# A change to a kernel

A Trainium2 kernel in raw Bass. Each change is traced through the code before it is run; then its result is given, and at the end why.

## The inputs

From the reference program:

~~~python
D_MODEL = 1024
BATCH = 1
SEQ = 512
DEPTH = 1
GRID_W = 64
CTX_LEN = 256
N_MIXERS = 4
N_MOD = 6
EPS = 1e-6
FFN_HIDDEN = -(-8 * D_MODEL // (3 * 256)) * 256
GLA_HEADS = 4
GLA_QK = D_MODEL // 2
GLA_VD = D_MODEL
GLA_DK = GLA_QK // GLA_HEADS
GLA_DV = GLA_VD // GLA_HEADS
GLA_RANK = 16
GLA_GATE_NORM = 16.0
GLA_CHUNK = 64
GLA_IN = 2 * GLA_QK + GLA_VD + D_MODEL + 2 * GLA_RANK
HY_SHORT = 3
HY_BANDS = 16
HY_EMB = 1 + 2 * HY_BANDS
HY_FILTER_DIM = 64
HY_DECAY_TARGET = 1e-2
HY_FAST_DECAY = 0.3
HY_SLOW_DECAY = 1.5
ML_HEADS = 4
ML_INNER = 2 * D_MODEL
ML_DH = ML_INNER // ML_HEADS
ML_BLOCK = 4
ML_NBLOCKS = ML_INNER // ML_BLOCK
ML_CONV = 3
ML_CHUNK = 64
S5_GROUP = 16
S5_GROUPS = D_MODEL // S5_GROUP
S5_STATE = 64
S5_DT_MIN = 1e-3
S5_DT_MAX = 1e-1
N_GLA = (DEPTH + 3) // N_MIXERS
N_HY = (DEPTH + 2) // N_MIXERS
N_ML = (DEPTH + 1) // N_MIXERS
N_S5 = DEPTH // N_MIXERS
MIX_WIDTH = D_MODEL
POOL_WIDTH = MIX_WIDTH // 2
POOL_WINDOWS = (2, 4, 8, 16)
RET_HEADS = 4
def setup_inputs(seed=0):
    out = dict(first_inputs(seed))
    for name, value in second_inputs(seed + 1).items():
        if name != "x":
            out[name + "_2"] = value
    return out
def setup_inputs(seed=0):
    import zlib
    import numpy as np
    out = dict(_drawn_inputs(seed))
    spreads = {}
    factors = {'gla_norm_g': 5.065,
     'ffn1_norm_2': 3.046,
     'pool_scale_2': 2.761,
     'ret_norm_2': 4.333,
     'ffn2_norm_2': 3.824}
    for name, (base, spread) in spreads.items():
        noise = np.random.default_rng([zlib.crc32(name.encode()), seed]).standard_normal(out[name].shape)
        drawn = base * np.exp(spread * noise) if base else spread * noise
        out[name] = jnp.asarray(drawn.astype(out[name].dtype))
    for name, factor in factors.items():
        out[name] = (out[name] * factor).astype(out[name].dtype)
    return out
~~~

## The kernel

This version passes the check below. Parts that the changes do not touch are left out, as marked.

~~~python
from contextlib import ExitStack, contextmanager
import numpy as np
import concourse.bass as bass
from concourse import mybir
ALU = mybir.AluOpType
ACT = mybir.ActivationFunctionType
F32 = mybir.dt.float32
F32R = mybir.dt.float32r
U32 = mybir.dt.uint32
P = 128
D = 1024
T = 512
TC = 256
KD = D // P
# ... lines 15 to 17 left out
CPU = UC // P
UNIT = KD * UC
EPS = 1e-6
# ... lines 21 to 28 left out
PAIRS = T // P
HR = 4
RCH = T // P
# ... lines 32 to 35 left out
for _name, _w in (("c", 2 * KD), ("mod_b", 6 * KD), ("norm_g", 4 * KD), ("b_gate", 2 * HG), ("gla_g", 2),
                  ("ffn1_g", KD), ("mix_g", KD), ("pool_scale", 4), ("ret_g", 4), ("ffn2_g", KD),
                  ("final_g", KD)):
    COLS[_name] = _n
    _n += _w
# ... lines 41 to 46 stand in the diff
    def __init__(self, eng):
        self.eng, self.n, self.i, self.per = eng, {}, None, {}
    def expect(self, sem, more=1):
        self.n[sem] = self.n.get(sem, 0) + more
    def has(self, sem):
        return self.n.get(sem, 0) > 0
    def now(self, sem, back=0):
        value = self.n.get(sem, 0) - back
        assert value > 0, str(sem)
        if self.i is not None and self.per.get(sem, 0):
            value = self.i * self.per[sem] + value
        return value
    def next(self, sem, more=1):
        self.expect(sem, more)
        return self.now(sem)
    def upto(self, sem, value):
        self.n[sem] = max(value, self.n.get(sem, 0))
        return self.now(sem)
    @contextmanager
    def loop(self, turns, per):
        start = dict(self.n)
        with self.eng.Fori(0, turns) as i:
            self.i, self.per = i, per
            yield i
            self.i = None
        for sem, n in self.n.items():
            grown = n - start.get(sem, 0)
            assert grown == per.get(sem, 0), (str(sem), grown, per.get(sem, 0))
            self.n[sem] = start.get(sem, 0) + turns * grown
        self.per = {}
def build(nc, a):
    with ExitStack() as ctx:
# ... lines 79 to 95 left out
        KB = 1024
        base = nc.sbuf_base
# ... lines 98 to 107 left out
        a_hi = place("a_hi", [P, KD, T], F32R, act_at)
        a_lo = place("a_lo", [P, KD, T], F32R, act_at + 16 * KB)
# ... lines 110 to 142 left out
        m_hi = place("m_hi", [P, KD, T], F32R, big)
        m_lo = place("m_lo", [P, KD, T], F32R, big + 16 * KB)
# ... lines 145 to 147 left out
        gr = place("gr", [P, HR, T], F32, big + 56 * KB)
# ... lines 149 to 155 left out
        ret_sq_t = [place(f"ret_sq_t{s}", [P, T], F32, big + (64 + 2 * s) * KB) for s in range(2)]
        tmp = [place(f"tmp{s}", [P, T]) for s in range(4)]
        col4 = place("col4", [P, 16])
        root4 = place("root4", [P, 16])
# ... lines 160 to 176 left out
        ident = place("ident", [P, P])
# ... lines 178 to 182 left out
        roots = place("roots", [P, T], F32, reset_at)
        bank = [ctx.enter_context(nc.psum_tensor(f"bank{b}", [P, T], F32)) for b in range(8)]
        ready = [sem(f"bank_ready{b}") for b in range(8)]
        free = [sem(f"bank_free{b}") for b in range(8)]
        raw_loaded = [sem(f"raw_loaded{s}") for s in range(2)]
        hi_done = [sem(f"weight_hi_done{s}") for s in range(2)]
        lo_done = [sem(f"weight_lo_done{s}") for s in range(2)]
        unit_used = [sem(f"unit_used{s}") for s in range(2)]
# ... lines 191 to 206 left out
        var_done, root_done, diag_done = sem("mean_square_done"), sem("inverse_root_done"), sem("diagonal_done")
        y_squared, sum_step = sem("y_squared"), sem("square_sum_step")
        y_scaled, x_added = sem("y_scaled"), sem("x_added")
        scaled, norm_hi, norm_lo = sem("norm_scaled"), sem("norm_hi_done"), sem("norm_lo_done")
        silu_done, prod_done, gate_hi, gated = sem("silu_done"), sem("product_done"), sem("gated_hi_done"), sem("gated_done")
        chunk_done, sq_done = sem("chunk_done"), sem("chunk_squared")
        pair_out = [sem(f"column_pair_out{j}") for j in range(2)]
        gate_scaled, up_scaled = sem("gate_scaled"), sem("up_scaled")
        roots_spread, roots_copied = sem("norm_roots_spread"), sem("norm_roots_copied")
        pool_step, ret_sums_done = sem("pool_step"), sem("retention_sums_done")
        pool_squared, gate_out = sem("pool_squared"), sem("retention_gate_scaled")
# ... lines 218 to 229 left out
        u_copied, pooled, mixed_hi, mixed_lo = sem("pool_input_copied"), sem("pooled_done"), sem("mixed_hi_done"), sem("mixed_lo_done")
        roped, ret_in, ret_scores = sem("rotated"), sem("retention_operand_done"), sem("retention_scores_done")
        ktok_done, r_state, v_copied = sem("key_turned"), sem("retention_state_done"), sem("v_copied")
        gate_silu, ret_sq = sem("gate_silu_done"), sem("retention_squared")
        sums_ready, roots_ready = sem("square_sums_ready"), sem("roots_spread")
# ... lines 235 to 238 left out
        silu_in, up_ready, out_ready = sem("ffn_gate_ready"), sem("ffn_up_ready"), sem("ffn_out_ready")
        proj_ready, pool_mapped, mix_out = sem("projection_ready"), sem("pool_mapped"), sem("mix_out_ready")
# ... lines 241 to 244 left out
        def col(name, j=0, n=1):
            return cols[:, COLS[name] + j:COLS[name] + j + n]
# ... lines 247 to 252 left out
        def _(sp):
# ... lines 254 to 294 left out
            def ffn(w_in, w_out):
                both = {x[s]: 1 for x in (hi_done, lo_done) for s in range(2)}
                for n in range(3):
                    load(n % 2, w_in[n])
                with cnt.loop(F // UC - 2, both) as i:
                    for n in (3, 4):
                        load(n % 2, w_in[bass.ds(i * 2 + n, 1)].rearrange("u p w -> p (u w)"))
                load(1, w_in[2 * F // UC - 1])
                with cnt.loop(D // UC, {x: 2 for x in both}) as i:
                    for j, (k0, k1) in enumerate(OUT_PARTS):
                        src = w_out[bass.ds(i, 1), :, k0 * UC:k1 * UC].rearrange("u p w -> p (u w)")
                        load(j % 2, src, (k1 - k0) * UC)
# ... lines 307 to 391 left out
        def _(pe):
            cnt = Counts(pe)
            filled = [False] * 8
# ... lines 395 to 398 left out
            def mm(out, lhs, rhs, first, last):
                return pe.matmul(out, lhs, rhs, start=first, stop=last, skip_group_check=True)
            def mm3(out, lhs, rhs, first, last):
                mm(out, lhs[0], rhs[0], first, False)
                mm(out, lhs[0], rhs[1], False, False)
                return mm(out, lhs[1], rhs[0], False, last)
            def weights(s, k, c):
                return w_hi[s][:, k, c * P:(c + 1) * P], w_lo[s][:, k, c * P:(c + 1) * P]
            def mod_map(g):
                pe.wait_ge(mod_used, 2 * g + 2)
                for j in range(4):
                    m = mm(bank[7][:, 4 * g + j:4 * g + j + 1], mod_sum[g % 2][:, j * P:(j + 1) * P], ones[:, 0:1], True, True)
                m.then_inc(mod_mapped, 1)
            def unit(s, banks, acts, by_chunk=None, says=None, roots_to=None):
                pe.wait_ge(lo_done[s], cnt.next(lo_done[s]))
                for b in banks:
                    take(b)
                order = [(k, c) for k in range(KD) for c in range(CPU)] if by_chunk else \
                        [(k, c) for c in range(CPU) for k in range(KD)]
# ... lines 418 to 428 stand in the diff
                    if roots_to is not None and order.index((k, c)) == KD - 1:
                        broadcast(roots_to, T, tmp[3], roots_spread)
            def token_sums(b, col0, src, n, first, last):
                for j in range(n // P):
                    m = mm(bank[b][:, col0 + j:col0 + j + 1], src[:, j * P:(j + 1) * P], ones[:, 0:1], first and j == 0, last)
                return m
            def broadcast(b, n, diag, says=roots_ready):
                pe.wait_ge(diag_done, cnt.next(diag_done))
                mm(bank[b][:, 0:n], ones[:], diag[:, 0:n], True, True).then_inc(says, 1)
            def stats_summed(b):
                token_sums(b, 0, sq_sum, T, True, True).then_inc(sums_ready, 1)
# ... lines 440 to 685 left out
            def term_sums(n):
                pe.wait_ge(y_terms, 14 * n + 13)
                token_sums(6, 0, dec_k[0], T, True, True).then_inc(sums_ready, 1)
                pe.wait_ge(y_terms, 14 * n + 14)
                token_sums(5, 0, dec_k[1], T, True, True)
                pe.wait_ge(sum_step, cnt.next(sum_step, KD))
                token_sums(5, PAIRS, dec_k[2], T, True, True).then_inc(sums_ready, 1)
                spread_roots(7, 0)
            def first_pair(roots_at=None):
                pe.wait_ge(lo_done[0], cnt.next(lo_done[0]))
                for u, k in PAIR_ORDER:
                    if (u, k) == (1, 0):
                        pe.wait_ge(lo_done[1], cnt.next(lo_done[1]))
                    if u == 0:
                        pe.wait_ge(norm_lo, cnt.next(norm_lo))
                    for c in range(CPU):
                        m = mm3(bank[2 * u + c][:], weights(u, k, c), (a_hi[:, k], a_lo[:, k]), k == 0, k == KD - 1)
                        if k == KD - 1:
                            m.then_inc((silu_in, up_ready)[u], 1)
                    if (u, k) == roots_at:
                        spread_roots(4, 2 * PAIRS, roots_spread)
# ... lines 707 to 713 stand in the diff
                        pe.wait_ge(gate_free, cnt.now(gate_free))
                    if first and pair:
                        if cnt.has(up_free):
                            pe.wait_ge(up_free, cnt.now(up_free))
                        first_pair((0, 5) if scaled else None)
                        cnt.expect(gate_free, CPU)
                        cnt.expect(up_free, CPU)
                        if scaled:
                            cnt.expect(gated, CPU)
                        return
                    unit(0, (0, 1), (a_hi, a_lo), norm_lo if first else None, silu_in)
                    cnt.expect(gate_free, CPU)
                    if first and scaled:
                        pe.wait_ge(sum_step, cnt.next(sum_step, KD))
# ... lines 728 to 733 stand in the diff
                        cnt.expect(gated, CPU)
                    filled[0] = filled[1] = filled[2] = filled[3] = False
                def out_body():
                    for j in range(2):
                        pe.wait_ge(pair_out[j], cnt.now(pair_out[j]))
                        for q, (k0, k1) in enumerate(OUT_PARTS):
                            s = q % 2
                            pe.wait_ge(lo_done[s], cnt.next(lo_done[s]))
                            if k1 == KF:
                                pe.wait_ge(gated, cnt.now(gated))
                            for c in range(CPU):
                                b = 4 + 2 * j + c
                                for k in range(k0, k1):
                                    m = mm3(bank[b][:], weights(s, k - k0, c), (g_hi[:, k], g_lo[:, k]), k == 0, k == KF - 1)
                                if k1 == KF:
                                    m.then_inc(out_ready, 1)
                            if k1 < KF:
                                m.then_inc(unit_used[s], 1)
                        cnt.expect(pair_out[j])
# ... lines 753 to 764 left out
            def x_summed():
                pe.wait_ge(sum_step, cnt.next(sum_step, KD))
                stats_summed(6)
# ... lines 768 to 796 left out
            def pool_map(g):
                pe.wait_ge(pooled, cnt.next(pooled))
                if g:
                    pe.wait_ge(mixed_lo, cnt.upto(mixed_lo, g))
                mm(bank[6][:], pool_w[:, g], pool_u[g][:], True, True).then_inc(pool_mapped, 1)
            def ret_scores_of(h):
                pe.wait_ge(ret_in, cnt.next(ret_in, 2))
                if h:
                    pe.wait_ge(ret_scores, cnt.upto(ret_scores, h))
                for t in range(RCH):
                    s = slice(t * P, (t + 1) * P)
                    m = mm(bank[4][:, s], kr[:, h, s], qr[:, h, s], True, True)
                m.then_inc(ret_scored, 1)
                if h:
                    pe.wait_ge(ktok_done, cnt.upto(ktok_done, h))
                for t in range(RCH):
                    m = pe.transpose(bank[5][:, t * P:(t + 1) * P], ret_k[h % 2][:, t * P:(t + 1) * P], ident[:])
                m.then_inc(ret_keys, 1)
            def ret_states_of(h):
                pe.wait_ge(ktok_done, cnt.upto(ktok_done, h + 1))
                if h:
                    pe.wait_ge(r_state, cnt.upto(r_state, 3 * h))
                for t in range(RCH - 1):
                    m = mm(bank[7][:, t * P:(t + 1) * P], ret_kt[h % 2][:, t * P:(t + 1) * P], vr[:, t, h * P:(h + 1) * P], True, True)
                m.then_inc(ret_kv, 1)
            def ret_out_of(h):
                b = h % 2
                if h >= 2:
                    pe.wait_ge(ret_o, cnt.upto(ret_o, h - 1))
                pe.wait_ge(ret_scores, cnt.upto(ret_scores, h + 1))
                for t in range(RCH):
                    s = slice(t * P, (t + 1) * P)
                    mm(bank[b][:, s], vr[:, t, h * P:(h + 1) * P], ret_p[h % 2][:, s], t == 0, False)
                for t in range(1, RCH):
                    s = slice(t * P, (t + 1) * P)
                    pe.wait_ge(r_state, cnt.upto(r_state, 3 * h + t))
                    m = mm(bank[b][:, s], rstate[:, h % 2, t - 1], ret_q[h % 2][:, s], False, t == RCH - 1)
# ... lines 834 to 881 stand in the diff
            cnt = Counts(act)
            def split_hi(s):
                act.wait_ge(raw_loaded[s], cnt.next(raw_loaded[s], 16))
                nc.scalar.activation(flat(w_hi[s]), flat(w_raw[s]), ACT.Copy).then_inc(hi_done[s], 1)
            def stream_squares(src, n, chunks, pair=0):
                for m in chunks:
# ... lines 888 to 891 left out
                    nc.scalar.activation(tmp[pair + m % 2][:, 0:n], src[:, m], ACT.Square).then_inc(sq_streamed, 1)
                if KD - 1 in chunks:
                    cnt.expect(streamed_sum, 2)
            def norm_his(dst, n, shift=None, chunks=range(KD)):
                for m in chunks:
                    act.wait_ge(scaled, cnt.next(scaled))
# ... lines 898 to 1051 left out
            def y_parts(n, m, b, done):
# ... lines 1053 to 1056 left out
                nc.scalar.activation((tmp[0] if m else dec_k[0])[:], bank[b][:], ACT.Square).then_inc(done, 1)
                act.wait_ge(y_gained, KD * n + m + 1)
                if m >= 2:
                    act.wait_ge(sum_step, KD * n + m)
                nc.scalar.activation((tmp[2] if m else dec_k[2])[:], y[:, m], ACT.Square).then_inc(y_squared, 1)
            for n in range(4):
                for c in range(CPU):
                    m = CPU * n + c
                    b = (2, 3, 0, 1)[m % 4]
                    act.wait_ge(ready[b], cnt.next(ready[b]))
# ... lines 1067 to 1081 stand in the diff
                    if first and pair:
                        act.wait_ge(silu_in, CPU if not scaled else cnt.next(silu_in, CPU))
                        split_hi(0)
                    elif first and scaled:
                        act.wait_ge(silu_in, cnt.next(silu_in, CPU))
                        split_hi(0)
                        copy_roots(5)
                    if not scaled and cnt.has(gated):
                        act.wait_ge(gated, cnt.now(gated))
                    for c in range(CPU):
                        if scaled:
                            act.wait_ge(gate_scaled, cnt.next(gate_scaled))
                            nc.scalar.activation(tmp[c][:], tmp[c][:], ACT.Silu).then_inc(silu_done, 1)
                        else:
                            act.wait_ge(silu_in, cnt.next(silu_in))
                            nc.scalar.activation(tmp[c][:], bank[c][:], ACT.Silu).then_inc(silu_done, 1)
                    if not (first and (scaled or pair)):
                        split_hi(0)
                    act.wait_ge(up_ready, cnt.next(up_ready, CPU))
                    if not scaled:
                        cnt.expect(gated, CPU)
# ... lines 1103 to 1108 stand in the diff
                        split_hi(1)
                        if not (final and j == 1):
                            act.wait_ge(unit_used[0], cnt.next(unit_used[0]))
                            split_hi(0)
                            if scaled:
                                act.wait_ge(out_ready, cnt.next(out_ready, CPU))
                            else:
                                for c in range(CPU):
                                    act.wait_ge(out_ready, cnt.next(out_ready))
                                    y_parts(1, 4 * i + 2 * j + c, 4 + 2 * j + c, pair_out[j] if c else chunk_done)
                group(True)
                with cnt.loop(F // UC - 1, {raw_loaded[0]: 16, raw_loaded[1]: 16, up_ready: CPU,
                                            **({gate_scaled: CPU} if scaled else {silu_in: CPU, gated: CPU})}):
                    group()
# ... lines 1123 to 1135 stand in the diff
            ffn(scaled=False, pair=True)
            split_hi(1)
            for m in range(KD):
                act.wait_ge(x_added, KD + m + 1)
# ... lines 1140 to 1150 stand in the diff
            copy_roots(6)
            act.wait_ge(proj_ready, cnt.next(proj_ready, CPU))
            split_hi(1)
            for n in range(2, 6):
                act.wait_ge(proj_ready, cnt.next(proj_ready, CPU))
                split_hi(n % 2)
            for n in range(2):
                for b in (2 * n, 2 * n + 1):
                    act.wait_ge(ready[b], cnt.next(ready[b]))
                    for j in range(2):
                        t = 2 * (b % 2) + j
                        nc.scalar.activation(vr[:, t, n * UC:(n + 1) * UC], bank[b][:, j * UC:(j + 1) * UC], ACT.Copy,
                                             scale=root4[:, t:t + 1]).then_inc(v_copied, 1)
                split_hi(n)
            def pool_upper(g):
                act.wait_ge(pool_mapped, cnt.next(pool_mapped))
                nc.scalar.activation(m_hi[:, g], bank[6][:], ACT.Copy, scale=col("pool_scale", g)).then_inc(mixed_hi, 1)
# ... lines 1168 to 1195 stand in the diff
                act.wait_ge(scaled, cnt.next(scaled))
                nc.scalar.activation(m_hi[:, 4 + h], gr[:, h], ACT.Copy).then_inc(mixed_hi, 1)
            for n in range(4):
# ... lines 1199 to 1205 stand in the diff
        @block.vector
        def _(dve):
            cnt = Counts(dve)
            V = nc.vector
            def split_lo(s):
                dve.wait_ge(hi_done[s], cnt.next(hi_done[s]))
                V.tensor_tensor(flat(w_lo[s]), flat(w_raw[s]), flat(w_hi[s]).bitcast(F32), ALU.subtract).then_inc(lo_done[s], 1)
# ... lines 1213 to 1231 left out
            def mean_square(b, n, width):
                dve.wait_ge(sums_ready, cnt.next(sums_ready))
                V.tensor_scalar(col4[:, 0:n], bank[b][:, 0:n], 1.0 / width, EPS, ALU.mult, ALU.add).then_inc(var_done, 1)
            def diagonal(dst, n, c0=0):
                V.tensor_tensor(dst[:, 0:n * P].rearrange("p (t q) -> p t q", q=P), spread(ident[:], 1, [P, n, P]),
                                spread(root4[:, c0:c0 + n], 2, [P, n, P]), ALU.mult).then_inc(diag_done, 1)
# ... lines 1238 to 1387 left out
            def block_factors():
# ... lines 1389 to 1391 left out
                for d in range(2):
                    to, frm = (slice(1, PAIRS), slice(0, PAIRS - 1))[::1 if d == 0 else -1]
                    first = 0 if d == 0 else PAIRS - 1
# ... lines 1395 to 1575 left out
            def x_lower(m, gains):
                dve.wait_ge(norm_hi, cnt.next(norm_hi))
                V.scalar_tensor_tensor(a_lo[:, m], xT[:, m], gains(m), a_hi[:, m].bitcast(F32),
                                       ALU.mult, ALU.subtract).then_inc(norm_lo, 1)
                cnt.expect(norm_lo)
# ... lines 1581 to 1586 left out
            def sum_pair(banks, chunks, half, to_x, j, squares):
# ... lines 1588 to 1591 left out
                for c in range(CPU):
                    out = pair_out[j] if c else chunk_done
                    if half:
                        dve.wait_ge(out_ready, cnt.next(out_ready))
                    else:
                        dve.wait_ge(mix_out, cnt.next(mix_out))
# ... lines 1598 to 1600 left out
                    else:
                        V.scalar_tensor_tensor(at[c], b, 0.5 if half else 1.0, at[c], ALU.mult, ALU.add).then_inc(out, 1)
                    cnt.expect(out)
                    if squares:
                        dve.wait_ge(out, cnt.now(out))
                        dve.wait_ge(sum_step, cnt.now(sum_step))
                        V.tensor_tensor(tmp[c][:], at[c], at[c], ALU.mult).then_inc(sq_done, 1)
# ... lines 1608 to 1614 stand in the diff
                        if scaled:
                            dve.wait_ge(roots_copied, cnt.next(roots_copied))
                    else:
                        split_lo(1)
                    if first and scaled and not pair:
                        x_roots(5)
                    if scaled:
                        for c in range(CPU):
# ... lines 1623 to 1625 left out
                            V.tensor_tensor(tmp[c][:], bank[c][:], roots[:], ALU.mult).then_inc(gate_scaled, 1)
                    if not (first and (scaled or pair)):
                        split_lo(0)
                    for c in range(CPU):
                        dve.wait_ge(up_ready, cnt.next(up_ready))
                        if scaled:
                            V.tensor_tensor(tmp[2 + c][:], bank[2 + c][:], roots[:], ALU.mult).then_inc(up_scaled, 1)
                            cnt.expect(up_scaled)
                        else:
# ... lines 1635 to 1638 left out
                            V.tensor_tensor(tmp[2 + c][:], tmp[c][:], bank[2 + c][:], ALU.mult).then_inc(prod_done, 1)
                            cnt.expect(prod_done)
                            V.tensor_tensor(hidden(g_hi, m0, c), tmp[c][:], bank[2 + c][:], ALU.mult).then_inc(gate_hi, 1)
                            cnt.expect(gate_hi)
                    if scaled:
                        for c in range(CPU):
                            dve.wait_ge(silu_done, cnt.next(silu_done))
                            dve.wait_ge(up_scaled, cnt.now(up_scaled, 1 - c))
                            V.tensor_tensor(tmp[2 + c][:], tmp[2 + c][:], tmp[c][:], ALU.mult).then_inc(prod_done, 1)
                            cnt.expect(prod_done)
                        for c in range(CPU):
                            dve.wait_ge(prod_done, cnt.now(prod_done, 1 - c))
                            V.tensor_scalar(hidden(g_hi, m0, c), tmp[2 + c][:], 1.0, None, ALU.mult).then_inc(gate_hi, 1)
                            cnt.expect(gate_hi)
                    for c in range(CPU):
                        dve.wait_ge(prod_done, cnt.now(prod_done, 1 - c))
                        dve.wait_ge(gate_hi, cnt.now(gate_hi, 1 - c))
                        V.tensor_tensor(hidden(g_lo, m0, c), tmp[2 + c][:], hidden(g_hi, m0, c).bitcast(F32), ALU.subtract).then_inc(gated, 1)
                        cnt.expect(gated)
# ... lines 1658 to 1663 stand in the diff
                            split_lo(0)
                        if not to_x:
                            for c in range(CPU):
                                cnt.expect(out_ready)
                                done = pair_out[j] if c else chunk_done
                                cnt.expect(done)
# ... lines 1670 to 1676 stand in the diff
                        return t[:, m0 + c]
                    return t[:, bass.ds(m0 * CPU + (CPU + c), 1)].rearrange("p o t -> p (o t)")
                group(0, True)
                for j in range(2):
                    V.memset(sq_sum[:, j * (T // 2):(j + 1) * (T // 2)], 0.0).then_inc(pair_out[j], 1)
                    cnt.expect(pair_out[j])
                with cnt.loop(F // UC - 1, {hi_done[0]: 1, hi_done[1]: 1, up_ready: CPU, silu_done: CPU,
                                            prod_done: CPU, gate_hi: CPU, gated: CPU, silu_in: CPU,
                                            **({up_scaled: CPU} if scaled else {})}) as i:
                    group(i)
                dve.wait_ge(gated, cnt.now(gated))
# ... lines 1688 to 1701 stand in the diff
                if m < KD:
                    y_by_root(1, m)
# ... lines 1704 to 1711 stand in the diff
            def pool_input(n):
                for c in range(CPU):
                    b = CPU * n + c
                    dve.wait_ge(proj_ready, cnt.next(proj_ready))
                    V.tensor_tensor(pool_u[b][:], bank[b][:], roots[:], ALU.mult).then_inc(u_copied, 1)
            def rotate(n):
                dst = kr if n < 4 else qr
                for c in range(CPU):
# ... lines 1720 to 1722 left out
                    dve.wait_ge(proj_ready, cnt.next(proj_ready))
# ... lines 1724 to 1729 left out
                    V.tensor_tensor(dst[:, h], dst[:, h], t[:], ALU.add).then_inc(roped, 1)
# ... lines 1731 to 1747 left out
            def ret_inputs(h):
                for out, x, r in ((ret_q[h % 2], qr, 0), (ret_k[h % 2], kr, 1)):
                    V.tensor_tensor(out[:].rearrange("p (t q) -> p t q", q=P), x[:, h].rearrange("p (t q) -> p t q", q=P),
                                    spread(decay[:, r, h], 1, [P, RCH, P]), ALU.mult).then_inc(ret_in, 1)
            def ret_decayed_scores(h):
                dve.wait_ge(ret_scored, cnt.next(ret_scored))
                V.tensor_tensor(ret_p[h % 2][:].rearrange("p (t q) -> p t q", q=P), bank[4][:].rearrange("p (t q) -> p t q", q=P),
                                spread(decay[:, 2, h], 1, [P, RCH, P]), ALU.mult).then_inc(ret_scores, 1)
            def ret_state(h):
                whole = float((1.0 - 2.0 ** (-5.0 - h)) ** P)
                dve.wait_ge(ret_kv, cnt.next(ret_kv))
                r = rstate[:, h % 2]
                V.tensor_scalar(r[:, 0], bank[7][:, 0:P], 1.0, None, ALU.mult).then_inc(r_state, 1)
                cnt.expect(r_state)
                for t in (1, 2):
                    dve.wait_ge(r_state, cnt.now(r_state))
                    V.scalar_tensor_tensor(r[:, t], r[:, t - 1], whole, bank[7][:, t * P:(t + 1) * P], ALU.mult, ALU.add).then_inc(r_state, 1)
                    cnt.expect(r_state)
            def ret_gated(h):
                dve.wait_ge(ret_sq, cnt.next(ret_sq))
                if h == 0:
                    dve.wait_ge(gate_silu, cnt.upto(gate_silu, 1))
                dve.wait_ge(gate_silu, cnt.upto(gate_silu, h + 1))
                V.scalar_tensor_tensor(gr[:, h], bank[h % 2][:], col("ret_g", h), gr[:, h], ALU.mult, ALU.mult).then_inc(ret_o, 1)
                cnt.expect(ret_o)
            def pool_lower(g):
# ... lines 1774 to 1783 stand in the diff
            dve.wait_ge(pooled, 4)
# ... lines 1785 to 1813 stand in the diff
            dve.wait_ge(ret_o, cnt.now(ret_o))
            for h in range(HR):
                dve.wait_ge(roots_ready, cnt.next(roots_ready))
                V.tensor_tensor(gr[:, h], gr[:, h], bank[4 + h][:], ALU.mult).then_inc(scaled, 1)
                if h:
                    head_lower(h - 1)
            head_lower(HR - 1)
# ... lines 1821 to 1831 stand in the diff
                V.scalar_tensor_tensor(y_ffn[:, m], xT[:, m], col("final_g", m), bank[6][:], ALU.mult, ALU.mult).then_inc(out_done, 1)
def _units(w):
    n = w.shape[1] // UC
# ... lines 1835 to 1921 left out
~~~

## The check

Each version is built for the chip and then run in the instruction-level simulator with its race detector on. The run must end, and the outputs must be finite and agree with the reference within bounds. A version can fail by a data race, a semaphore race, a deadlock, NaN or inf, wrong values, a read of memory that it has not written, or a refusal by the build. The simulator fills memory that was never written with NaN and refuses most reads of bytes that still belong to an earlier tile.

## Change 1, to the kernel above

~~~diff
--- before.py
+++ after.py
@@ -41,6 +41,7 @@
 NCOLS = _n
 GATE_ORDER = [d * HG + h for h in range(HG) for d in range(2)]
 MOD_PARTS = 16
+MIX_BANKS = ((2, 3), (0, 1), (4, 5), (2, 3))
 PAIR_ORDER = ((0, 0), (0, 1), (1, 0), (0, 2), (1, 1), (0, 3), (0, 4), (1, 2), (0, 5), (1, 3), (0, 6), (0, 7),
               (1, 4), (1, 5), (1, 6), (1, 7))
 class Counts:
@@ -418,11 +419,6 @@
                 for k, c in order:
                     if by_chunk is norm_lo and c == 0:
                         pe.wait_ge(norm_lo, cnt.next(norm_lo))
-                    if by_chunk is mixed_lo and c == 0 and k == KD - HR:
-                        for h in range(HR):
-                            broadcast(4 + h, T, tmp[h])
-                    if by_chunk is mixed_lo and c == 0 and k >= KD - HR:
-                        pe.wait_ge(mixed_lo, cnt.upto(mixed_lo, k + 1))
                     m = mm3(bank[banks[c]][:], weights(s, k, c), (acts[0][:, k], acts[1][:, k]), k == 0, k == KD - 1)
                     if k == KD - 1:
                         m.then_inc(says or ready[banks[c]], 1)
@@ -707,7 +703,7 @@
                 filled[0] = filled[1] = filled[2] = filled[3] = False
             term_sums(0)
             spread_roots(4, PAIRS)
-            def ffn(scaled=True, pair=False, unroll=False):
+            def ffn(scaled=True, pair=False, unroll=False, up_after=None):
                 gate_free, up_free = (gate_scaled, up_scaled) if scaled else (silu_done, gated)
                 def group(first=False):
                     if cnt.has(gate_free):
@@ -728,6 +724,8 @@
                         token_sums(5, 0, sq_sum, T, True, True).then_inc(sums_ready, 1)
                     if cnt.has(up_free):
                         pe.wait_ge(up_free, cnt.now(up_free))
+                    if first and up_after:
+                        pe.wait_ge(*up_after)
                     unit(1, (2, 3), (a_hi, a_lo), None, up_ready, roots_to=5 if first and scaled else None)
                     cnt.expect(up_free, CPU)
                     if scaled:
@@ -834,48 +832,79 @@
                 m.then_inc(ret_o_ready, 1)
             def ret_sums_of(h):
                 pe.wait_ge(ret_sq, cnt.next(ret_sq))
-                return token_sums(6, RCH * h, ret_sq_t[h % 2], T, True, True)
+                return token_sums(7, 3 * P + RCH * h, ret_sq_t[h % 2], T, True, True)
+            def gate_chunk(i):
+                s, c = i // CPU, i % CPU
+                if c == 0:
+                    pe.wait_ge(lo_done[s], cnt.next(lo_done[s]))
+                if i >= CPU:
+                    pe.wait_ge(gate_silu, cnt.upto(gate_silu, gates_before + i - 1))
+                for k in range(KD):
+                    m = mm3(bank[2 + c][:], weights(s, k, c), (a_hi[:, k], a_lo[:, k]), k == 0, k == KD - 1)
+                m.then_inc(proj_ready, 1)
+            def mix_part(n, ks):
+                for k in ks:
+                    pe.wait_ge(mixed_lo, cnt.upto(mixed_lo, k + 1))
+                    for c in range(CPU):
+                        m = mm3(bank[MIX_BANKS[n][c]][:], weights(n % 2, k, c), (m_hi[:, k], m_lo[:, k]), k == 0, k == KD - 1)
+                        if k == KD - 1:
+                            m.then_inc(mix_out, 1)
+            gates_before = cnt.n.get(gate_silu, 0)
             pe.wait_ge(v_copied, cnt.next(v_copied, 8))
-            filled[2] = filled[3] = False
             ret_scores_of(0)
-            unit(0, (2, 3), (a_hi, a_lo), says=proj_ready)
+            gate_chunk(0)
             ret_states_of(0)
+            ret_scores_of(1)
+            gate_chunk(1)
+            ret_out_of(0)
             pool_map(0)
-            ret_scores_of(1)
-            ret_out_of(0)
+            ret_states_of(1)
+            gate_chunk(2)
+            ret_out_of(1)
             pool_map(1)
-            pe.wait_ge(gate_silu, cnt.next(gate_silu, CPU))
-            filled[2] = filled[3] = False
-            unit(1, (2, 3), (a_hi, a_lo), says=proj_ready)
-            ret_states_of(1)
-            pool_map(2)
             ret_scores_of(2)
-            ret_out_of(1)
-            pool_map(3)
+            gate_chunk(3)
+            pe.wait_ge(r_state, cnt.upto(r_state, 6))
+            ret_sums_of(0).then_inc(ret_sums_done, 1)
+            ret_sums_of(1).then_inc(ret_sums_done, 1)
             ret_states_of(2)
             ret_scores_of(3)
+            pool_map(2)
+            pe.wait_ge(lo_done[0], cnt.next(lo_done[0]))
+            pe.wait_ge(gate_silu, cnt.upto(gate_silu, gates_before + 4))
+            mix_part(0, (0,))
             ret_out_of(2)
             ret_states_of(3)
-            pe.wait_ge(mixed_lo, cnt.upto(mixed_lo, 4))
-            ret_sums_of(0).then_inc(ret_sums_done, 1)
-            ret_sums_of(1).then_inc(ret_sums_done, 1)
+            pool_map(3)
+            mix_part(0, (1, 2))
             ret_out_of(3)
+            mix_part(0, (3,))
             ret_sums_of(2)
             ret_sums_of(3).then_inc(sums_ready, 1)
+            pe.wait_ge(lo_done[1], cnt.next(lo_done[1]))
             pe.wait_ge(ret_o, cnt.upto(ret_o, HR))
-            pe.wait_ge(gate_silu, cnt.next(gate_silu, CPU))
+            mix_part(1, range(3))
+            pe.wait_ge(root_done, 12)
+            for h in range(HR):
+                for t in range(RCH):
+                    c = RCH * h + t
+                    m = mm(bank[4 + h][:, t * P:(t + 1) * P], root4[:, c:c + 1].to_broadcast([P, P]), ident[:], True, True)
+                m.then_inc(roots_ready, 1)
+            mix_part(1, (3,))
+            mix_part(0, range(4, KD))
+            mix_part(1, range(4, KD))
             base = [cnt.n.get(pair_out[j], 0) for j in range(2)]
-            for n in range(4):
-                for b in range(4):
-                    filled[b] = False
-                if n >= 2:
-                    pe.wait_ge(pair_out[n % 2], cnt.upto(pair_out[n % 2], base[n % 2] + 1))
-                unit(n % 2, ((0, 1), (2, 3))[n % 2], (m_hi, m_lo), mixed_lo if n == 0 else None, mix_out)
-            for j in range(2):
-                pe.wait_ge(pair_out[j], cnt.upto(pair_out[j], base[j] + 2))
-            for b in range(4):
+            pe.wait_ge(lo_done[0], cnt.next(lo_done[0]))
+            mix_part(2, range(KD))
+            pe.wait_ge(lo_done[1], cnt.next(lo_done[1]))
+            pe.wait_ge(pair_out[0], cnt.upto(pair_out[0], base[0] + 1))
+            mix_part(3, range(KD))
+            pe.wait_ge(pair_out[1], cnt.upto(pair_out[1], base[1] + 1))
+            for b in range(8):
                 filled[b] = False
-            ffn(unroll=True)
+            cnt.expect(pair_out[0])
+            cnt.expect(pair_out[1])
+            ffn(unroll=True, up_after=(pair_out[1], base[1] + 2))
             x_summed()
         @block.scalar
         def _(act):
@@ -1067,15 +1096,15 @@
                     y_parts(0, m, b, y_squared)
                 split_hi(n % 2)
             cnt.expect(sum_step, KD)
-            def x_upper(gains):
-                for m in range(KD):
+            def x_upper(gains, chunks):
+                for m in chunks:
                     done = pair_out[m // 2 % 2] if m % 2 else chunk_done
                     act.wait_ge(done, cnt.next(done))
                     nc.scalar.activation(a_hi[:, m], xT[:, m], ACT.Copy, scale=gains(m)).then_inc(norm_hi, 1)
             def copy_roots(b):
                 act.wait_ge(roots_spread, cnt.next(roots_spread))
                 nc.scalar.activation(roots[:], bank[b][:], ACT.Copy).then_inc(roots_copied, 1)
-            def ffn(scaled=True, final=False, pair=False):
+            def ffn(scaled=True, final=False, pair=False, next_gains=None):
                 def group(first=False):
                     if not (first and pair):
                         split_hi(1)
@@ -1103,6 +1132,9 @@
                 def out_body(final=False, i=None):
                     for j in range(2):
                         split_hi(1)
+                        p = 2 * i + j - 1 if i is not None else -1
+                        if next_gains is not None and p >= 0:
+                            x_upper(next_gains, (CPU * p, CPU * p + 1))
                         act.wait_ge(unit_used[0], cnt.next(unit_used[0]))
                         split_hi(0)
                         act.wait_ge(unit_used[1], cnt.next(unit_used[1]))
@@ -1123,13 +1155,9 @@
                 if final:
                     out_body()
                     out_body(True)
-                elif not scaled:
+                else:
                     out_body(i=0)
                     out_body(i=1)
-                else:
-                    with cnt.loop(2, {raw_loaded[0]: 64, raw_loaded[1]: 64, unit_used[0]: 4, unit_used[1]: 2,
-                                      out_ready: 2 * CPU}):
-                        out_body()
                 if scaled:
                     cnt.expect(silu_in, F // P - CPU)
             norm_his(a_hi, T, lambda m: mod[:, 3 * KD + m, 0:1])
@@ -1140,11 +1168,11 @@
                 nc.scalar.activation(a_hi[:, m], xT[:, m], ACT.Copy, scale=col("ffn1_g", m)).then_inc(norm_hi, 1)
                 if m == 5:
                     copy_roots(4)
-            ffn(pair=True)
             cnt.expect(chunk_done, KD // 2)
             for j in range(2):
                 cnt.expect(pair_out[j], 4)
-            x_upper(lambda m: col("mix_g", m))
+            ffn(pair=True, next_gains=lambda m: col("mix_g", m))
+            x_upper(lambda m: col("mix_g", m), (6, 7))
             split_hi(1)
             act.wait_ge(proj_ready, cnt.next(proj_ready, CPU))
             split_hi(0)
@@ -1168,28 +1196,30 @@
             def turned(h):
                 act.wait_ge(ret_keys, cnt.next(ret_keys))
                 nc.scalar.activation(ret_kt[h % 2][:], bank[5][:], ACT.Copy).then_inc(ktok_done, 1)
-            def gate_unit(n):
-                for c in range(CPU):
-                    act.wait_ge(gate_out, cnt.next(gate_out))
-                    g = gr[:, CPU * n + c]
-                    nc.scalar.activation(g, g, ACT.Silu).then_inc(gate_silu, 1)
-                pool_upper(2 * n)
-                split_hi(n)
+            def gate_chunk(i):
+                act.wait_ge(gate_out, cnt.next(gate_out))
+                nc.scalar.activation(gr[:, i], gr[:, i], ACT.Silu).then_inc(gate_silu, 1)
             def ret_square(h):
                 act.wait_ge(ret_o_ready, cnt.next(ret_o_ready))
                 nc.scalar.activation(ret_sq_t[h % 2][:], bank[h % 2][:], ACT.Square).then_inc(ret_sq, 1)
             turned(0)
-            gate_unit(0)
+            gate_chunk(0)
             turned(1)
+            gate_chunk(1)
+            split_hi(0)
             ret_square(0)
+            pool_upper(0)
+            gate_chunk(2)
+            ret_square(1)
             pool_upper(1)
-            gate_unit(1)
             turned(2)
-            ret_square(1)
-            pool_upper(3)
+            gate_chunk(3)
+            split_hi(1)
             turned(3)
+            pool_upper(2)
             act.wait_ge(ret_sums_done, 1)
             ret_square(2)
+            pool_upper(3)
             act.wait_ge(ret_sums_done, 2)
             ret_square(3)
             for h in range(HR):
@@ -1199,7 +1229,9 @@
                 act.wait_ge(mix_out, cnt.next(mix_out, CPU))
                 if n < 3:
                     split_hi(n % 2)
-            x_upper(lambda m: col("ffn2_g", m))
+                if n:
+                    x_upper(lambda m: col("ffn2_g", m), (CPU * n - 2, CPU * n - 1))
+            x_upper(lambda m: col("ffn2_g", m), (6, 7))
             for j in range(2):
                 cnt.expect(pair_out[j])
             ffn(final=True)
@@ -1608,7 +1640,7 @@
                         dve.wait_ge(sq_done, cnt.next(sq_done))
                         V.tensor_tensor(sq_sum[:], sq_sum[:], tmp[c][:], ALU.add).then_inc(sum_step, 1)
                     cnt.expect(sum_step)
-            def ffn(to_x, scaled=True, last_ffn=False, pair=False):
+            def ffn(to_x, scaled=True, last_ffn=False, pair=False, next_gains=None):
                 def group(m0, first=False):
                     if first and pair:
                         split_lo(0)
@@ -1658,6 +1690,10 @@
                 def out_body(i, final=False):
                     for j in range(2):
                         split_lo(1)
+                        p = 2 * i + j - 1
+                        if next_gains is not None and p >= 0:
+                            x_lower(CPU * p, next_gains)
+                            x_lower(CPU * p + 1, next_gains)
                         split_lo(0)
                         split_lo(1)
                         if not (final and j == 1):
@@ -1670,7 +1706,7 @@
                                 m = 4 * i + 2 * j + c
                                 y_terms_of(1, m, (done, cnt.now(done)), 2 * KD + m + 1)
                             continue
-                        chunks = [bass.ds(i * 4 + (2 * j + c), 1) if not isinstance(i, int) else 4 * i + 2 * j + c for c in range(CPU)]
+                        chunks = [4 * i + 2 * j + c for c in range(CPU)]
                         sum_pair((4 + 2 * j, 5 + 2 * j), chunks, True, to_x, j, last_ffn or not to_x)
                 def hidden(t, m0, c):
                     if isinstance(m0, int):
@@ -1688,14 +1724,9 @@
                 if last_ffn:
                     out_body(0)
                     out_body(1, True)
-                elif not to_x:
+                else:
                     out_body(0)
                     out_body(1)
-                else:
-                    with cnt.loop(2, {hi_done[0]: 4, hi_done[1]: 4, out_ready: 2 * CPU, chunk_done: 2,
-                                      sum_step: 2 * CPU, pair_out[0]: 1, pair_out[1]: 1,
-                                      **({} if to_x else {sq_done: 2 * CPU})}) as i:
-                        out_body(i)
             ffn(False, scaled=False, pair=True)
             residual_roots(1)
             for m in range(KD + 2):
@@ -1704,8 +1735,8 @@
                 if m >= 2:
                     x_lower(m - 2, lambda m: col("ffn1_g", m))
             dve.wait_ge(root_done, cnt.next(root_done))
-            ffn(True, pair=True)
-            for m in range(KD):
+            ffn(True, pair=True, next_gains=lambda m: col("mix_g", m))
+            for m in (6, 7):
                 x_lower(m, lambda m: col("mix_g", m))
             split_lo(1)
             x_roots(6)
@@ -1774,10 +1805,9 @@
                 dve.wait_ge(mixed_hi, cnt.next(mixed_hi))
                 V.scalar_tensor_tensor(m_lo[:, g], bank[6][:], col("pool_scale", g), m_hi[:, g].bitcast(F32),
                                        ALU.mult, ALU.subtract).then_inc(mixed_lo, 1)
-            def gate_input(n):
-                for c in range(CPU):
-                    dve.wait_ge(proj_ready, cnt.next(proj_ready))
-                    V.tensor_tensor(gr[:, CPU * n + c], bank[2 + c][:], roots[:], ALU.mult).then_inc(gate_out, 1)
+            def gate_input(i):
+                dve.wait_ge(proj_ready, cnt.next(proj_ready))
+                V.tensor_tensor(gr[:, i], bank[2 + i % CPU][:], roots[:], ALU.mult).then_inc(gate_out, 1)
             ret_inputs(0)
             ret_inputs(1)
             split_lo(1)
@@ -1785,29 +1815,30 @@
             ret_decayed_scores(0)
             gate_input(0)
             ret_state(0)
+            ret_decayed_scores(1)
+            gate_input(1)
+            split_lo(0)
+            ret_gated(0)
             pool_lower(0)
-            split_lo(0)
-            ret_decayed_scores(1)
-            ret_gated(0)
+            ret_inputs(2)
+            ret_state(1)
+            gate_input(2)
+            ret_gated(1)
             pool_lower(1)
-            ret_inputs(2)
-            gate_input(1)
-            ret_state(1)
-            pool_lower(2)
+            ret_decayed_scores(2)
+            ret_inputs(3)
+            gate_input(3)
             split_lo(1)
-            ret_decayed_scores(2)
-            ret_gated(1)
-            pool_lower(3)
-            ret_inputs(3)
             ret_state(2)
             ret_decayed_scores(3)
+            pool_lower(2)
             ret_gated(2)
             ret_state(3)
+            pool_lower(3)
             ret_gated(3)
-            mean_square(6, HR * RCH, P)
+            dve.wait_ge(sums_ready, cnt.next(sums_ready))
+            V.tensor_scalar(col4[:, 0:HR * RCH], bank[7][:, 3 * P:3 * P + HR * RCH], 1.0 / P, EPS, ALU.mult, ALU.add).then_inc(var_done, 1)
             dve.wait_ge(root_done, cnt.next(root_done))
-            for h in range(HR):
-                diagonal(tmp[h], RCH, RCH * h)
             def head_lower(h):
                 dve.wait_ge(mixed_hi, cnt.next(mixed_hi))
                 V.tensor_tensor(m_lo[:, 4 + h], gr[:, h], m_hi[:, 4 + h].bitcast(F32), ALU.subtract).then_inc(mixed_lo, 1)
@@ -1821,11 +1852,11 @@
             V.memset(sq_sum[:], 0.0).then_inc(dve_step, 1)
             dve.wait_ge(dve_step, cnt.next(dve_step))
             for n in range(4):
-                sum_pair((2 * (n % 2), 2 * (n % 2) + 1), (CPU * n, CPU * n + 1), False, True, n % 2, False)
+                sum_pair(MIX_BANKS[n], (CPU * n, CPU * n + 1), False, True, n % 2, False)
                 if n < 3:
                     split_lo(n % 2)
-            for m in range(KD):
-                x_lower(m, lambda m: col("ffn2_g", m))
+                for m in ((), (0, 1), (2, 3), (4, 5, 6, 7))[n]:
+                    x_lower(m, lambda m: col("ffn2_g", m))
             ffn(True, last_ffn=True)
             stats(6, tmp[3])
             for m in range(KD):
~~~

### Trace

**Step 1. Hunks in order, no judgement.**
- `MIX_BANKS`: new table, mix unit n uses banks (2,3), (0,1), (4,5), (2,3).
- PE `unit`: the `mixed_lo` branches go (broadcasts from `tmp[h]`, per-k waits).
- PE `ffn`: new `up_after`, a wait before the up unit.
- PE retention: sums move from bank 6 to bank 7 columns 384..399. `gate_chunk` and `mix_part` are new, the order is new, roots are spread from `root4` under `root_done >= 12`, and `pair_out` bookkeeping changes.
- ACT: `x_upper` takes chunks, `ffn` takes `next_gains`, scaled output bodies unroll, `expect` lines move before `ffn(pair=True)`, gate and mix order change.
- DVE: `ffn` takes `next_gains`, output loop unrolls, `gate_input(i)`, new retention order, mean square from bank 7, diagonals gone, mix with `MIX_BANKS` and interleaved `x_lower`.

**Step 2. Counters for early `x_upper` in the second ffn.** The first ffn gives `chunk_done` 4, and `pair_out[j]` one memset plus two outputs, 3. The second ffn's memset makes 4. The moved lines expect exactly 4 and 4 before the call. Then m=0 waits `chunk_done` 5, m=1 waits `pair_out[0]` 5, m=2 waits 6, m=3 waits `pair_out[1]` 5, and m=5 waits `pair_out[0]` 6. The DVE sums chunk pair p with `j = p % 2`, the same map as `m // 2 % 2`.

**Step 3. Can that ffn deadlock?** At i=0, j=0, p is -1 and nothing is added. At j=1, ACT does `split_hi(1)`, then waits for sum pair 0. DVE reaches that sum after splits ACT issued in j=0, then does `split_lo(1)`, fed by the ACT split just made, then `x_lower(0)` and `(1)`, fed by `norm_hi`. Trip i=1, j=1 handles chunks 4 and 5; 6 and 7 follow the call on both engines. No wait points backwards.

Are `a_hi`/`a_lo` still read? PE's last group finished before its output matmuls, and `x_upper` waits for a sum that waits `out_ready`. Matmuls complete in program order, as the Trainium skill's TensorE page states. The write is safe.

**Step 4. Loops unrolled.** The old ACT loop had per-trip `unit_used[0]` 4 and `unit_used[1]` 2; the body emits the same waits statically, so PE's unchanged increments match. DVE chunks are ints, as in the first ffn. In the final ffn `i=None` gives p=-1.

**Step 5. Gate chunks.** Chunk 0 waits `lo_done[0]`, chunk 2 waits `lo_done[1]`. Bank 2 is rewritten by chunk 2 after `gate_silu >= before + 1`, which follows `gate_input(0)`'s read; chunk 3 waits `before + 2` for bank 3. `split_hi(0)` follows ACT `gate_chunk(1)`, which followed PE chunk 1, so slot 0 is free. `split_hi(1)` follows chunk 3 likewise.

**Step 6. Three-queue run of the retention part.**
- DVE `ret_decayed_scores(0)` precedes PE `ret_scores_of(1)` (`ret_scores` 1). `turned(0)` gives `ktok_done` 1.
- `ret_out_of(0)` needs `r_state` 3; DVE `ret_state(0)` needs only `ret_states_of(0)`.
- DVE `ret_gated(0)` needs `ret_square(0)`, issued after `split_hi(0)`. `ret_inputs(2)` then overwrites `ret_q[0]`, whose reader `ret_out_of(0)` finished before `ret_sq` 1. `ret_inputs(3)` sits after `ret_gated(1)` in the same way.
- PE `ret_scores_of(2)` needs `ret_in` 6 and `ret_scores` 2. Chunk 3 needs silu 2. All precede on their queues.
- PE `ret_scores_of(3)` needs `ret_scores` 3, `ktok_done` 3, `ret_in` 8; none depends on later PE work.
- `pool_map(2)` needs `mixed_lo` 2, and `pool_lower(1)` precedes `ret_decayed_scores(2)`. `ret_out_of(2)` needs `ret_o` 1 and `r_state` 9.
- ACT `pool_upper(2)` needs `pool_mapped` 3, issued before `ret_out_of(2)`. `ret_square(2)` needs `ret_sums_done` 1, issued earlier still.
- `pool_map(3)` needs `mixed_lo` 3, and DVE `pool_lower(2)` needs only `pool_upper(2)`. `mix_part(0,(3,))` needs `mixed_lo` 4: `pool_lower(3)` after `ret_state(3)`, whose `ret_kv` precedes it on PE.
- `ret_square(3)` needs `ret_sums_done` 2, already given.

The order has no cycle.

**Step 7. Bank 7 shared by states and sums.** Can PE write while DVE reads? Sums 0 and 1 follow `r_state` 6, when DVE has finished `ret_state(1)`. States 2 wait 6, states 3 wait 9, sums 2 and 3 follow `ret_out_of(3)`, which waited 12. DVE reads the sums after `sums_ready`.

Do written bits spoil the sums? `token_sums` starts at j=0, clearing the bank's bits, and j=1..3 then overwrite columns with clear bits. Later `start=True` state matmuls clear bits only, and columns 0..383 are disjoint from 384..399. The PSUM page says data stay when bits are cleared, and no state group accumulates across matmuls. Values survive.

**Step 8. Spread of the roots.** Output [m,n] = sum over k of `root4[k,c]` times `ident[k,n]` = `root4[n,c]` on every m, as the diagonal gave. Both operands are four-byte SBUF data; one `root4` column is broadcast along the free dimension. Bank 4 is free by `ret_scores` 4, bank 5 by `ktok_done` 4, bank 6 by `mixed_lo` 4, bank 7 because `root_done` follows `var_done`. The DVE product waits `roots_ready` once per h.

Is 12 the right absolute count? The `root_done` increments are in left-out lines; too small would give stale roots, too large a hang. Nothing printed contradicts 12. The removed diagonals take away four `diag_done` increments and the removed broadcasts four waits, so later counts agree.

**Step 9. Mix banks.** Mix 0 starts in 2,3 after `gate_silu` before+4. Mix 1 starts in 0,1 after `ret_o` 4, and `ret_square(3)` was waited by sums 3. Banks 4..7 carry roots until all `scaled`; mix 2 in 4,5 comes after `mixed_lo` 8, which implies it. Mix 3 in 2,3 waits `pair_out[0] >= base+1`, set after DVE read mix 0. Each accumulation owns a whole bank, so interleaving mix 0 and 1 clears nobody's bits.

`mix_out` rises for n=0, 1, 2, 3 in order. ACT reloads slot 0 after mix 0 and slot 1 after mix 1.

**Step 10. Into the last ffn.** Gate banks 0,1 are free by `pair_out[1] >= base+1`. Up banks 2,3 wait `base+2` through `up_after`, the sum of mix 3. The sums in bank 5 come after all eight `norm_lo`, later than DVE's read of mix 2. The two `cnt.expect` lines restore `base+2` for `out_body`.

ACT's x chunks 0,1 go at n=1, 2,3 at n=2, 4,5 at n=3, then 6,7; DVE has (0,1), (2,3), (4..7). At n=3 DVE has finished sum pair 3 before lowering. `a_hi`'s last retention reader was gate chunk 3.

**Step 11. Weighing.** No ordering, bank or counter fault was found. The riskiest new access is the PE read of `root4` under `root_done, 12`, closed only as far as the printed text goes; next is bank 7's reuse, closed by `cnt.upto(r_state, 6)` and by the `r_state` wait in `ret_out_of(3)`. Hidden aliasing and the hidden root count leave some doubt. The forecast is a pass.

Verdict before the run: it passes the check (chance of passing: 83 in 100).

### Result

The version passed the check. It also gave the right result on a Trainium2 chip.

## Why change 1 passed

A near version deadlocked:

~~~text
DeadlockException: Deadlock detected!
simulate(): machine quiescent with 5 timeline(s) still parked — deadlock:
  The program has branches, so an instruction said to be still to come may never run.
  Core 0: PE is stuck at I-6000 (EventSemaphore, just before kernel.py:401): weight_lo_done0 (Sem120) is 72 and must be >= 73. Everything found on this core that adds to it has run; DVE I-9414 (TensorTensor, kernel.py:1246) is the last in program order.
  Core 0: SP is stuck at I-9456 (EventSemaphore, just after kernel.py:321): barrier_Pool_Activation_PE_DVE_SP_release (Sem97) is 0 and must be >= 1. PL I-9459 (EventSemaphore) would add 4, but comes 1 instruction after I-9458, where PL is stuck.
[cut]
~~~

From that version to this one:

~~~diff
--- before.py
+++ after.py
@@ -906,6 +906,4 @@
             cnt.expect(pair_out[1])
             ffn(unroll=True, up_after=(pair_out[1], base[1] + 2))
-            x_summed()
-            ffn(unroll=True)
             x_summed()
         @block.scalar
~~~

The retention and mix rework could most easily have broken at a reused PSUM bank. The printed waits hold. Bank 7's sums come after `cnt.upto(r_state, 6)` and after the `r_state` waits of `ret_out_of(3)`. Mix 3 reuses banks 2,3 only after `pair_out[0]` reaches `base[0] + 1`. The last ffn's up unit waits for `up_after`, the sum of mix 3.

The near run tests another condition: every PE `ffn` needs one on ACT and DVE to supply weights. Here, after the mix, PE calls `ffn(unroll=True, up_after=(pair_out[1], base[1] + 2))` and `x_summed()` once, against ACT's `ffn(final=True)` and DVE's `ffn(True, last_ffn=True)`. The near version adds `ffn(unroll=True)` and another `x_summed()` on PE alone. Its message has PE needing `weight_lo_done0` at 73 while it stands at 72 and everything found that adds to it has run, DVE's last `TensorTensor` included. That fits a `split_lo(0)` that was never issued; the exact wait is likely the extra ffn's first `lo_done[0]` wait. The rule, from code and message: a PE wait needs a matching increment.

The trace in hindsight. The forecast was right. Steps 5 to 10 decided it: banks 2,3, bank 7, banks 4 to 7, then banks 0 to 3 at the last ffn. Recounted: second-ffn waits 5, 5, 6, 5, 6; `r_state` 6, 9 and 12; `base[1] + 1` and `base[1] + 2`. Step 8's `root_done` 12 rested on left-out lines; the pass shows that it is reached and that the roots came out right in these runs. Step 11's hidden aliasing did no harm in the simulator or on the chip run. The trace never matched PE's `ffn` calls with those of ACT and DVE, which is what the near version breaks.

To carry over. When a change edits one engine's sequence of `ffn` calls, count the calls on each engine and match every `lo_done` wait on PE with an increment of it on DVE. When PSUM banks are reassigned, find for each first write the wait that proves the last reader finished.
